# A change to a kernel

A Trainium2 kernel in Tile. Each change is traced through the code before it is run; then its result is given, and at the end why.

## The inputs

From the reference program:

~~~python
D_MODEL = 1024
BATCH = 1
SEQ = 512
DEPTH = 1
EPS = 1e-6
GLA_HEADS = 4
GLA_HDK = 48
GLA_HDV = 96
GLA_DK = GLA_HEADS * GLA_HDK
GLA_DV = GLA_HEADS * GLA_HDV
GLA_LR = 16
GLA_TAU = 16.0
GLA_CHUNK = 64
SB_HEADS = 6
SB_HD = 64
SB_W = SB_HEADS * SB_HD
SB_BLOCK = 128
POOL_WINDOWS = (2, 4, 8, 16)
POOL_GROUPS = 4
POOL_GC = 64
POOL_W = POOL_GROUPS * POOL_GC
POOL_MAX = 16
D_MIX = GLA_DV + SB_W + POOL_W
PROJ_SIZES = (GLA_DK, GLA_DK, GLA_DV, GLA_DV, GLA_LR, SB_W, SB_W, SB_W, POOL_W)
D_PROJ = GLA_DK * 2 + GLA_DV * 2 + GLA_LR + SB_W * 3 + POOL_W
MOE_GROUPS = 4
MOE_EPG = 8
N_EXPERTS = MOE_GROUPS * MOE_EPG
MOE_TOPK = 2
D_EXPERT = 256
PLE_DIM = 256
kernel_name = "hybrid_gla_stickbreak_pool_hmoe"
_drawn_inputs = setup_inputs
def setup_inputs(seed: int = 0) -> dict:
    key = jax.random.key(seed)
    ks = jax.random.split(key, 24)
    L, D = DEPTH, D_MODEL
    nrm = lambda k, shape, s: jax.random.normal(k, shape, jnp.float32) * s
    gain = lambda k, shape: 1.0 + 0.02 * jax.random.normal(k, shape, jnp.float32)
    return {
        "x": nrm(ks[0], (BATCH, SEQ, D), 1.0),
        "p": nrm(ks[1], (DEPTH, BATCH, SEQ, PLE_DIM), 1.0),
        "norm1_g": gain(ks[2], (L, D)),
        "w_in": nrm(ks[3], (L, D, D_PROJ), D ** -0.5),
        "gla_w_lr2": nrm(ks[4], (L, GLA_LR, GLA_DK), GLA_LR ** -0.5),
        "gla_b_lr": nrm(ks[5], (L, GLA_DK), 0.1),
        "gla_norm_g": gain(ks[6], (L, GLA_HDV)),
        "pool_w": nrm(ks[7], (L, POOL_GROUPS, POOL_GC, POOL_GC), POOL_GC ** -0.5),
        "pool_scale": gain(ks[8], (L, POOL_W)),
        "w_out": nrm(ks[9], (L, D_MIX, D), D_MIX ** -0.5),
        "norm2_g": gain(ks[10], (L, D)),
        "router_group_w": nrm(ks[11], (L, D, MOE_GROUPS), D ** -0.5),
        "router_group_b": nrm(ks[12], (L, MOE_GROUPS), 0.01),
        "router_exp_w": nrm(ks[13], (L, D, N_EXPERTS), D ** -0.5),
        "router_exp_b": nrm(ks[14], (L, N_EXPERTS), 0.01),
        "exp_w_gate": nrm(ks[15], (L, N_EXPERTS, D, D_EXPERT), D ** -0.5),
        "exp_w_up": nrm(ks[16], (L, N_EXPERTS, D, D_EXPERT), D ** -0.5),
        "exp_w_down": nrm(ks[17], (L, N_EXPERTS, D_EXPERT, D), D_EXPERT ** -0.5),
        "ple_norm_g": gain(ks[18], (L, D)),
        "ple_gate_w": nrm(ks[19], (L, D, D), D ** -0.5),
        "ple_gate_b": nrm(ks[20], (L, D), 0.01),
        "ple_proj_w": nrm(ks[21], (L, PLE_DIM, D), PLE_DIM ** -0.5),
        "final_norm_g": gain(ks[22], (D,)),
    }
def setup_inputs(seed=0):
    import zlib
    import numpy as np
    out = dict(_drawn_inputs(seed))
    spreads = {}
    factors = {'gla_norm_g': 14.157,
     'pool_scale': 11.63,
     'router_group_b': 8.0,
     'router_exp_b': 18.707,
     'ple_norm_g': 64.0,
     'ple_gate_b': 64.0,
     'final_norm_g': 8.01,
     'norm2_g': 4.388}
    for name, (base, spread) in spreads.items():
        noise = np.random.default_rng([zlib.crc32(name.encode()), seed]).standard_normal(out[name].shape)
        drawn = base * np.exp(spread * noise) if base else spread * noise
        out[name] = __import__('jax').numpy.asarray(drawn.astype(out[name].dtype))
    for name, factor in factors.items():
        out[name] = (out[name] * factor).astype(out[name].dtype)
    return out
~~~

## The kernel

This version passes the check below. Parts that the changes do not touch are left out, as marked.

~~~python
from contextlib import ExitStack, nullcontext
import concourse.bass as bass
import concourse.tile as tile
from concourse import mybir
from concourse._compat import with_exitstack
F32 = mybir.dt.float32
F32R = mybir.dt.float32r
BF = mybir.dt.bfloat16
I32 = mybir.dt.int32
U32 = mybir.dt.uint32
U8 = mybir.dt.uint8
AF = mybir.ActivationFunctionType
ALU = mybir.AluOpType
PSUM = bass.MemoryType.PSUM
P = 128
S = 512
D = 1024
NT = S // P
KC = D // P
EPS = 1e-6
NWP = 5
WO_EARLY = (4, 5, 6, 7)
WO_LATE = (3, 0, 1, 2)
W_IN = (384, 400, 384, 384, 256, 384, 384)
FILL = (8, 3, 0, 1, 0, 1, 0, 1, 0, 1, 1, 1, 4, 2, 2, 2, 9)
PLE = {8: 5, 9: 5, 10: 5, 11: 5, 12: 4, 13: 4, 14: 4}
AHEAD = 3
NR, NL = 4, 9
CLEAR = (7, 8, 9, 10)
CAP = 64
def bcast(ap, parts=P):
    return bass.AP(tensor=ap.tensor, offset=ap.offset, ap=[[0, parts]] + [list(a) for a in ap.ap])
class Banks:
    USES = {"pj": (0, 1, 2), "z": (3, 4, 5, 6), "po": (7,),
            "pe": (0, 1, 2), "gu": (0, 1), "dn": (2, 3), "sc": (4, 5), "s4": (4, 5, 2, 3), "pg": (0, 1, 2, 3),
            "xt": (6,), "ht": (7,), "dp": (2, 3), "z3": (4, 5, 6)}
    def __init__(self, pool):
        self.pool, self.n = pool, {}
    def __call__(self, name, use):
        i = self.n[use] = self.n.get(use, -1) + 1
        banks = self.USES[use]
        return self.pool.tile([P, 512], F32, name=name, tag=f"b{banks[i % len(banks)]}")
def rsqrt_cols(nc, pool, ms, n, tag, K):
    r = pool.tile([P, n], F32, name=tag, tag=tag, bufs=2)
    nc.gpsimd.tensor_tensor(r, ms, K["mhalf"][:, :n], ALU.pow)
    return r
def split(nc, h, l, src):
    nc.scalar.activation(h, src, AF.Copy)
    nc.vector.tensor_tensor(l, src, h.bitcast(F32), ALU.subtract)
def out_proj(nc, K, mixh, mixl, hf, t, ks):
    p = K["ps"]("po", "pj")
    n = 0
    ts_, hs = slice(t * P, (t + 1) * P), slice(hf * 512, hf * 512 + 512)
    for i, k in enumerate(ks):
        for a, b in ((mixh, 0), (mixh, 1), (mixl, 0)):
            nc.tensor.matmul(p, a[k][:, ts_], K["wo"][k][:, b, hs], start=(n == 0), stop=(n == 3 * len(ks) - 1))
            n += 1
        if i < len(ks) - 1:
            yield
    y = K["h1"][t][:, hs]
    nc.vector.tensor_tensor(y, y, p, ALU.add)
    yield
def mixers(ctx, tc, A, K, dbg):
    nc = tc.nc
    V, SC, PE, G = nc.vector, nc.scalar, nc.tensor, nc.gpsimd
    ident, mix, ps = K["ident"], K["mix"], K["ps"]
    sv = mix.tile([P, NT, 512], F32, name="sv", tag="m0")[:, :, :384]
    chunk = {}
    for i, js in ((3, (2, 3)), (1, (4, 5)), (2, (6, 7))):
        m = mix.tile([P, len(js), 2, S], F32R, name="mx", tag=f"m{i}")
# ... lines 71 to 75 left out
    pp = pctx.enter_context(tc.tile_pool(name="proj", bufs=1, side="left"))
    gectx = ExitStack()
    ge = gectx.enter_context(tc.tile_pool(name="ge", bufs=1, side="right"))
    gqT = ge.tile([P, 2, S], F32, name="gqT")
    gkT = ge.tile([P, 2, S], F32, name="gkT")
    gv = ge.tile([P, NT, 384], F32, name="gv")
    gs = ge.tile([P, NT, 384], F32, name="gs")
    sp = ge.tile([P, NT, 256], F32, name="sp")
    ntri = ge.tile([P, P], F32R, name="ntri")
    nones = ge.tile([P, P], F32R, name="nones")
    cum = ge.tile([P, P], F32R, name="cum")
    mask = ge.tile([P, 64], F32, name="mask")
    wlr2 = ge.tile([P, 256], F32, name="wlr2")
    wpool = ge.tile([P, 2, P], F32, name="wpool")
    pcol = ge.tile([P, 5], F32, name="pcol")
    pcorr = ge.tile([P, 2, 16], F32, name="pcorr")
    gng = ge.tile([P, 384], F32, name="gng")
    sbctx = ExitStack()
    sb = sbctx.enter_context(tc.tile_pool(name="sb", bufs=1, side="right"))
    half = lambda name: sb.tile([P, 16 + S], F32, name=name, tag="half", bufs=4)
    sqk = {}
    skl = K["eu"].tile([P, 3, S], F32R, name="skl", tag="u7")
    en = [0]
    def e_tile():
        n, en[0] = en[0] % 6, en[0] + 1
        return (gs, gv)[n // 3].rearrange("p t n -> p (t n)")[:, 512 * (n % 3):512 * (n % 3) + 512]
    def pj():
        return ps("pj", "pj")
    def pz():
        return ps("z", "z")
    xh = [pp.tile([P, S], F32R, name=f"xh{i}") for i in range(KC)]
    xl = [pp.tile([P, S], F32R, name=f"xl{i}") for i in range(KC)]
    g1 = pp.tile([P, KC], F32, name="g1")
    nc.scalar.dma_start(g1, A["norm1_g"])
    wp = []
    zeros = K["eu"].tile([P, 2048], F32, name="zero", tag="u6")
    G.memset(zeros[:, 256:], 0.0)
    def load_w(upto):
        with tc.high_priority() if len(wp) > 3 else nullcontext():
            while len(wp) < min(upto, 28):
                j, k0 = len(wp) // 4, 2 * (len(wp) % 4)
                raw = pp.tile([P, 2, 400], F32, name="wraw", tag="wraw", bufs=3)[:, :, :W_IN[j]]
                got = nc.sync.dma_start(raw, A["w_in"][j][:, k0:k0 + 2, :W_IN[j]])
                if len(wp) in CLEAR:
                    n = 256 * CLEAR.index(len(wp))
                    with tc.issue_after(got.ins):
                        nc.sync.dma_start(K["yd"][n:n + 256, :].rearrange("(p a) n -> p (a n)", a=2), zeros)
                w = pp.tile([P, 2, 2, 400], F32R, name="wp", tag="wp", bufs=NWP)[:, :, :, :W_IN[j]]
                split(nc, w[:, 0], w[:, 1], raw)
                wp.append(w)
    def piece(j, k):
        load_w(4 * j + k // 2 + NWP)
        w = wp[4 * j + k // 2]
        return w[:, 0, k % 2], w[:, 1, k % 2]
    xr = []
    for k in range(KC):
        tag, n = ("half", 4) if k < 7 else ("a", 2)
        xr.append(e_tile() if k < 3 else sb.tile([P, S], F32, name="xr", tag=tag, bufs=n))
        ld = nc.sync.dma_start(xr[k], A["xT"][k])
        if k % 2 == 0:
            load_w(k // 2 + 1)
        SC.activation(xh[k], xr[k], AF.Copy, scale=g1[:, k:k + 1])
        V.scalar_tensor_tensor(xl[k], xr[k], g1[:, k:k + 1], xh[k].bitcast(F32), ALU.mult, ALU.subtract)
    for k in range(KC):
# ... lines 140 to 143 left out
    with tc.issue_after(ld.ins):
        nc.sync.dma_start(ident, A["ident"])
        tri = sb.tile([P, 1280], F32, name="tri", tag="tl", bufs=2)[:, :256]
# ... lines 147 to 153 left out
    onec = pp.tile([P, 1], F32, name="onec")
    V.memset(onec, 1.0)
    ms = pp.tile([P, NT], F32, name="ms")
    rs = pp.tile([P, NT], F32, name="rs")
    R = pp.tile([P, S], F32, name="R")
    def warm(n):
        V.memset(zeros[:, :256], 0.0)
        z = zeros.bitcast(BF)[:, :512]
        p = pj()
        for _ in range(n):
            PE.matmul(p, z[:, :P], z, start=True, stop=True)
    def rms_cols():
        pm = ps("pm", "po")
        for t in range(NT):
            PE.matmul(pm[:, t:t + 1], xr[0][:, t * P:(t + 1) * P], onec, start=True, stop=True)
        V.tensor_scalar(ms, pm[:, :NT], 1.0 / D, EPS, ALU.mult, ALU.add)
        G.tensor_tensor(rs, ms, K["mhalf"][:, :NT], ALU.pow)
    def rms_row():
        pr = ps("pr", "po")
        for t in range(NT):
            PE.transpose(pr[:, t * P:(t + 1) * P], rs[:, t:t + 1].to_broadcast([P, P]), ident)
        SC.activation(R, pr, AF.Copy)
    def proj_T(j, blocks, at={}):
        p = [pj() for _ in blocks]
        n = 0
        for k in range(KC):
            at.get(k, int)()
            wh, wl = piece(j, k)
            for a, b in ((wh, xh), (wh, xl), (wl, xh)):
                for (i, _, _), q in zip(blocks, p):
                    PE.matmul(q, a[:, i * P:(i + 1) * P], b[k], start=(n == 0), stop=(n == 3 * KC - 1))
                n += 1
        def rest():
            for (_, out, scale), q in zip(blocks, p):
                if isinstance(out, list):
                    for i, o in enumerate(out):
                        V.tensor_tensor(o, q[64 * i:64 * i + 64], R[64 * i:64 * i + 64], ALU.mult)
                elif scale is None:
                    V.tensor_tensor(out, q, R, ALU.mult)
                else:
                    V.scalar_tensor_tensor(out, q, scale, R, ALU.mult, ALU.mult)
        return rest
    def proj_tok(j, out, at={}, lr=None):
# ... lines 197 to 210 left out
    def sb_head(h, out):
# ... lines 212 to 214 left out
        th = sb.tile([P, 1280], F32R, name="th", tag="th", bufs=2)
        tl = sb.tile([P, 1280], F32R, name="tl", tag="tl", bufs=2)
        a = out[i0] = sb.tile([P, 1280], F32, name="a", tag="a", bufs=2)
        below = None
        def parts(o, n, t):
            V.tensor_copy(th[:, o:o + n], t[:, :n])
            V.tensor_tensor(tl[:, o:o + n], t[:, :n], th[:, o:o + n].bitcast(F32), ALU.subtract)
# ... lines 222 to 276 left out
    def pool_mix(c, u):
        w = [sb.tile([P, 1280], F32, name="pw", tag=("a", "tl")[c], bufs=2)[:, :16 + S] for _ in range(2)]
# ... lines 279 to 293 left out
        SC.activation(y, p, AF.Copy, scale=pcol[:, 2 + c:3 + c])
        split(nc, mixh[6 + c], mixl[6 + c], y)
    def log_sigmoid(out, x, tmp):
        SC.activation(tmp, x, AF.Abs)
        SC.activation(tmp, tmp, AF.Exp, scale=-1.0)
        SC.activation(tmp, tmp, AF.Ln, bias=1.0)
        V.scalar_tensor_tensor(out, x, 0.0, tmp, ALU.min, ALU.subtract)
    def gate_decay():
        for t in range(NT):
            p = pz()[:, :256]
            r = slice(32 * t, 32 * t + 32)
            PE.matmul(p, lrT[r], wlr2[r], start=True, stop=True)
            log_sigmoid(sp[:, t], p, e_tile()[:, :256])
    def gate_silu(t):
        tmp, sig = (gl.tile([P, 384], F32, name=n, tag=n, bufs=2) for n in ("tmp", "sig"))
        log_sigmoid(sig, gs[:, t, :], tmp)
        SC.activation(sig, sig, AF.Exp)
        G.tensor_tensor(gs[:, t, :], gs[:, t, :], gng, ALU.mult)
        G.tensor_tensor(gs[:, t, :], gs[:, t, :], sig, ALU.mult)
    def qk(j, *which, at={}):
        src = [half("sq")[:, :S] for _ in which]
        out = proj_T(j, [(i, x, 0.125 if kind == "q" else None) for x, (i, kind, c) in zip(src, which)], at)
        def rest():
            out()
            for x, (i, kind, c) in zip(src, which):
                if c not in sqk:
                    sqk[c] = K["eu"].tile([P, 4, S], F32R, name="sqk", tag=f"u{4 + c}")
# ... lines 321 to 365 left out
    for k in WO_EARLY:
        w = K["wo"][k] = K["eu"].tile([P, 2, D], F32R, name="wo", tag=f"u{k}")
        for hf in range(2):
            raw = pp.tile([P, 2, 400], F32, name="wraw", tag="wraw", bufs=3).rearrange("p k n -> p (k n)")[:, :512]
# ... lines 370 to 374 left out
    hp = ctx.enter_context(tc.tile_pool(name="hp", bufs=1, side="left"))
    h1 = K["h1"] = [hp.tile([P, D], F32, name=f"h1_{t}") for t in range(NT)]
# ... lines 377 to 379 left out
    def fill(n):
        for _ in range(n):
            next(parts, None)
    gctx = ExitStack()
    gl = gctx.enter_context(tc.tile_pool(name="gl", bufs=1, side="right"))
    E1 = gl.tile([P, 2, S], F32, name="E1")
    spl, sph = (gl.tile([P, NT, 256], F32R, name="sp2", tag=tag) for tag in ("E2", "E3"))
    kot = sp
    spf = sp.rearrange("p t n -> p (t n)")
    att = [gl.tile([P, NT, 64], F32, name=f"att{h}") for h in range(4)]
    ST = mix.tile([P, 2, 7, 96], F32, name="ST", tag="m0")
    o = gv
    oms = gl.tile([P, NT, 4], F32, name="oms")
# ... lines 393 to 409 left out
    E2, E3 = (gl.tile([P, 2, S], F32, name=tag, tag=tag) for tag in ("E2", "E3"))
# ... lines 411 to 428 left out
    for t in range(NT):
        p = pz()
        for c in range(2):
            PE.transpose(p[:, c * P:(c + 1) * P], E3[:, c, t * P:(t + 1) * P], ident)
        SC.activation(kot[:, t, :], p[:, :256], AF.Copy)
    fill(FILL[1])
    gq2 = [gqT, E3]
    G.memset(E3[:64], 0.0)
    SC.activation(E3[64:], gqT[64:], AF.Copy)
    G.memset(gqT[64:], 0.0)
    for t in range(NT):
# ... lines 440 to 454 left out
    def heads(t):
# ... lines 456 to 461 left out
        for h in range(4):
            for par in range(2):
# ... lines 464 to 466 left out
                PE.matmul(p[64 * par:64 * par + 64, 96 * h:96 * h + 96], gq2[i][:, c, n * 64:n * 64 + 64], ST[:, c, n - 1],
                          start=False, stop=False, skip_group_check=True)
        SC.activation(o[:, t, :], p[:, :384], AF.Copy)
        for h in range(4):
            SC.activation(spf[:, (h % 2) * 96:(h % 2) * 96 + 96], p[:, 96 * h:96 * h + 96], AF.Square, accum_out=oms[:, t, h:h + 1])
# ... lines 472 to 475 left out
    def finish(t):
        p = ps("pt", "z")
        for c in range(3):
            PE.transpose(p[:, c * P:(c + 1) * P], o[:, t, c * P:(c + 1) * P], ident)
        pv = p[:, :384].rearrange("p (c n) -> p c n", c=3)
        ts_ = slice(t * P, (t + 1) * P)
        SC.activation(m[:, :, 0, ts_], pv[:, :2], AF.Copy)
        SC.activation(mixh[2][:, ts_], pv[:, 2], AF.Copy)
        V.tensor_tensor(m[:, :, 1, ts_], pv[:, :2], m[:, :, 0, ts_].bitcast(F32), ALU.subtract)
        V.tensor_tensor(mixl[2][:, ts_], pv[:, 2], mixh[2][:, ts_].bitcast(F32), ALU.subtract)
# ... lines 486 to 488 left out
    m = mix.tile([P, 2, 2, S], F32R, name="mx", tag="m0")
# ... lines 490 to 502 left out
def body(tc, A, out, dbg=None, stage=9):
    nc = tc.nc
    G = nc.gpsimd
    with ExitStack() as ctx:
        K = {}
        per = ctx.enter_context(tc.tile_pool(name="per", bufs=1, side="left"))
        K["mix"] = ctx.enter_context(tc.tile_pool(name="mix", bufs=1, side="right"))
        K["ident"] = per.tile([P, P], F32, name="ident")
        K["mhalf"] = per.tile([P, 16], F32, name="mhalf")
        G.memset(K["mhalf"], -0.5)
        K["eu"] = ctx.enter_context(tc.tile_pool(name="eu", bufs=1, side="left"))
        K["ps"] = Banks(ctx.enter_context(tc.tile_pool(name="ps", bufs=1, space=PSUM)))
        nc.scalar.preload_act_table_set("natural_log_exp_and_others")
        K["dram"] = ctx.enter_context(tc.tile_pool(name="dram", bufs=1, space=bass.MemoryType.DRAM))
        K["yd"] = K["dram"].tile([2 * S, D], F32, name="yd")
# ... lines 518 to 520 left out
def ffn(ctx, tc, A, K, mixh, mixl, out, dbg, stage):
    nc = tc.nc
    V, SC, PE, G = nc.vector, nc.scalar, nc.tensor, nc.gpsimd
    AX = mybir.AxisListType.X
    ident, mix = K["ident"], K["mix"]
    dram, yd = K["dram"], K["yd"]
    ul = ctx.enter_context(tc.tile_pool(name="ul", bufs=1, side="left"))
    cw = ctx.enter_context(tc.tile_pool(name="cw", bufs=1, side="left"))
    mw = ctx.enter_context(tc.tile_pool(name="mw", bufs=1, side="left"))
    ur = ctx.enter_context(tc.tile_pool(name="ur", bufs=1, side="right"))
    h1 = K["h1"]
    ring = [(ul, f"u{i}") for i in range(3, NL)] + [(K["eu"], f"u{k}") for k in WO_EARLY]
    ring += [(ul, "u2")] + [(ur, f"u{i}") for i in range(NR)]
    raw_slots = ring[NL - 4], (ul, "u2")
    wo_slots = [(ul, "u0"), (ul, "u1"), (mix, "m1"), (mix, "m2")]
    ring += wo_slots[:2]
    slot_of = {}
    def unit(dt, shape, slot=None):
        slot = slot or ring.pop(0)
        u = slot[0].tile(shape, dt, name="unit", tag=slot[1])
        slot_of[id(u)] = slot, u
        return u
    def free(*us):
        ring.extend(slot_of[id(u)][0] for u in us)
    def big(n, dt=F32, shape=(P, D)):
        return mw.tile(list(shape), dt, name="big", tag=f"big{n}")
    def xt_half(hf, dt=F32):
        return mw.tile([P, 4, P], dt, name="xT", tag=f"xT{hf}")
    order = ExitStack()
    order.enter_context(tc.manual_schedule(engines={mybir.EngineType.SP}))
    g2c = cw.tile([P, KC], F32, name="g2c")
    rw = cw.tile([P, KC, 36], F32, name="rw", tag="rw")
    rb = mw.tile([P, 36], F32, name="rb")
    cm = cw.tile([P, 3, P], BF, name="cm")
    io = cw.tile([P, 104], F32, name="io")
    g3c = cw.tile([P, KC], F32, name="g3c")
    stri, ones, identb = cm[:, 0], cm[:, 1], cm[:, 2]
    iota32, iota64 = io[:, 0:32], io[:, 32:96]
    cmf = cw.tile([P, 448], F32, name="cmf", tag="cmf")[:, :384]
    ps = K["ps"]
    wo = K["wo"]
    def load_wo():
        raws = [unit(F32, [P, 2, D], slot) for slot in raw_slots]
        for i, k in enumerate(WO_LATE):
            raw = raws[i // 2][:, i % 2]
            nc.sync.dma_start(raw, A["w_out"][k])
            wo[k] = unit(F32R, [P, 2, D], wo_slots[i])
            SC.activation(wo[k][:, 0], raw, AF.Copy)
            (V if i >= 2 else G).tensor_tensor(wo[k][:, 1], raw, wo[k][:, 0].bitcast(F32), ALU.subtract)
    def part(hf, t, ks):
        for _ in out_proj(nc, K, mixh, mixl, hf, t, ks):
            pass
    slab, loads = {}, []
    def load_units(m=96):
        while ring and m and len(slab) < 96:
            n, m = len(slab), m - 1
            n = n - n % 6 + (0, 3, 1, 4, 2, 5)[n % 6]
            slab[n] = unit(F32, [P, 2048])
            loads.append(nc.sync.dma_start(slab[n], A["w_exp"][n // 3, n % 3]).ins)
            if len(loads) > AHEAD:
                tc.add_manual_dep(loads[-1], loads[-1 - AHEAD].name,
                                  mybir.DependencyInfo(mybir.DependencyClass.Sync, mybir.DependencyReason.DATA))
    load_wo()
    load_units(6)
    nc.sync.dma_start(g2c, A["norm2_c"])
    nc.sync.dma_start(rw, A["router_w"])
    nc.sync.dma_start(cmf, A["count_m"])
    nc.sync.dma_start(io, A["iotas"])
    nc.sync.dma_start(g3c, A["ple_norm_c"])
    load_units(3)
    nc.sync.dma_start(rb, bcast(A["router_b"]))
    load_units(2)
    pl_in, eo = [], []
    def ple_load():
        pl_in.extend((big(0), unit(F32, [P, 2, D])))
        nc.sync.dma_start(pl_in[0], A["pT"])
        nc.sync.dma_start(pl_in[1], A["ple_proj_w"])
    def ple_steps():
        pT, pW = pl_in
        for j in range(8):
            t, hf = j // 2, j % 2
            p = ps("pe", "sc")
            for c in range(2):
                for k in range(2):
                    n = hf * 512 + c * 256
                    PE.matmul(p[:, c * 256:c * 256 + 256], pT[:, k * S + t * P:k * S + (t + 1) * P], pW[:, k, n:n + 256],
                              start=(k == 0), stop=(k == 1))
                    if c == k == 1:
                        SC.activation(eo[t // 2][:, t % 2, hf * 512:hf * 512 + 512], p, AF.Copy)
                    yield
    ple_left = ple_steps()
    def ple(n):
        for _ in range(n):
            next(ple_left, None)
    V.tensor_copy(cm.rearrange("p a b -> p (a b)"), cmf)
    V.tensor_tensor(rw, rw, g2c[:, :, None].to_broadcast([P, KC, 36]), ALU.mult)
    tnd = dram.tile([S, D], F32, name="tnd")
    Ab = mw.tile([P, NT, 32], BF, name="Ab")
    pr_ = cw.tile([P, 448], F32, name="pr", tag="cmf")
    posA = pr_[:, :128].rearrange("p (t e) -> p t e", t=NT)
    Rt = pr_[:, 128:].bitcast(BF).rearrange("p (t i c) -> p t i c", t=NT, i=16)
    V.tensor_copy(Rt[:, :, :, 6:8], io[:, 96:104].rearrange("p (t o c) -> p t o c", t=NT, o=1).to_broadcast([P, NT, 16, 2]))
    gp = mw.tile([P, NT, 8], F32, name="gp")
    V.memset(gp, -3.0e38)
    def small(name, n, dt=F32, bufs=2):
        return mw.tile([P, n], dt, name=name, tag=name, bufs=bufs)
    def zt(name):
        return ps(name, "z")
    rt_in, rt_r = {}, {}
    def route_in(t, hf):
        if hf == 0:
            rt_in[t] = small("ms2", 2), {}, ps("pl", "po")
        ms2, hT, pl = rt_in[t]
        hs = slice(hf * 512, hf * 512 + 512)
        p = zt("xt")
        for k in range(4):
            PE.transpose(p[:, k * P:(k + 1) * P], h1[t][:, (4 * hf + k) * P:(4 * hf + k + 1) * P], ident)
        hT[hf] = xt_half(hf)
        SC.activation(hT[hf].rearrange("p k n -> p (k n)"), p, AF.Copy)
        junk = mw.tile([P, 512], BF, name="junk", tag="hidT")
        SC.activation(junk, h1[t][:, hs], AF.Square, accum_out=ms2[:, hf:hf + 1])
    def logits(t, hf):
        ms2, hT, pl = rt_in[t]
        for k in range(4 * hf, 4 * hf + 4):
            PE.matmul(pl[:, :36], hT[hf][:, k % 4], rw[:, k], start=(k == 0), stop=(k == KC - 1))
    def route(t):
# ... lines 647 to 649 left out
        r = rt_r[t] = rsqrt_cols(nc, mw, ms, 1, f"rs2{t}", K)
        tn = big(t % 2)
        SC.activation(tn, h1[t], AF.Copy, scale=r)
        nc.scalar.dma_start(tnd[t * P:(t + 1) * P, :], tn)
        yield
# ... lines 655 to 662 left out
        yield
        gf, oh = small("gf", 1), small("oh4", 4)
        V.tensor_scalar(gf, gi[:, 0:1], 8.0, None, ALU.mult)
        yield
        V.tensor_scalar(oh, iota32[:, 0:32:8], gf, None, ALU.is_equal)
        yield
        pr, ein = small("pr", 32), small("ein", 8)
        V.tensor_tensor(pr.rearrange("p (g e) -> p g e", g=4), lg.rearrange("p (g e) -> p g e", g=4),
                        oh[:, :, None].to_broadcast([P, 4, 8]), ALU.mult)
        yield
        V.tensor_reduce(ein, pr.rearrange("p (g e) -> p e g", g=4), AX, ALU.add)
# ... lines 674 to 687 left out
    def position(t):
        pp = ps("pp", "z3" if t > 1 else "z")
        for j in range(t):
            PE.matmul(pp[:, :32], ones, Ab[:, j], start=(j == 0), stop=False)
        PE.matmul(pp[:, :32], stri, Ab[:, t], start=(t == 0), stop=True)
        V.scalar_tensor_tensor(posA[:, t], Ab[:, t], -1024.0, pp[:, :32], ALU.mult, ALU.add)
# ... lines 694 to 718 left out
    def run(steps, n=99):
        for _ in range(n):
            if next(steps, 0) == 0:
                return False
        return True
    with tc.manual_schedule(engines={mybir.EngineType.PE}):
        for hf in range(2):
            part(hf, 0, WO_LATE[:2])
        for n in range(len(halves) - 1):
            part(halves[n][1], halves[n][0], WO_LATE[2:] if n < 2 else WO_LATE)
            if n >= 2:
# ... lines 730 to 732 left out
            if n >= 2:
                t, hf = halves[n - 2]
                if hf:
                    run(route(t))
                    load_units(2)
                    if t > 0:
                        position(t - 1)
# ... lines 740 to 743 left out
        with tc.manual_schedule(engines={mybir.EngineType.DVE}):
# ... lines 745 to 749 left out
            run(last_part)
        ring.extend(((mix, "m3"), (mix, "m1"), (mix, "m2")))
        for hf in range(2):
            route_in(NT - 1, hf)
# ... lines 754 to 761 left out
    SL = mw.tile([P, 4, 10], F32, name="SL")
    wsl = mw.tile([P, 16], F32, name="wsl")
    idx = mw.tile([P, 16], I32, name="idx")
    idy = mw.tile([P, 16], I32, name="idy")
    xg2 = mix.tile([P, 2, D], F32, name="xg", tag="m0")
# ... lines 767 to 769 left out
    def slot_sums(i, c0, c1):
        p = ps("sl", "ht")
        for t in range(NT):
            PE.matmul(p[:, c0:c1], Dm[i][:, t].rearrange("p e s -> p (e s)"), Rt[:, t, i, c0:c1], start=(t == 0), stop=(t == NT - 1))
        V.tensor_copy(SL[:, i % 4, c0:c1], p[:, c0:c1])
    def one_hot(i, t):
        if t == 0:
            Dm[i] = mw.tile([P, NT, 2, 64], BF, name="Dm", tag="Dm")
        V.tensor_tensor(Dm[i][:, t], iota64[:, None, :].to_broadcast([P, 2, 64]),
                        posA[:, t, 2 * i:2 * i + 2, None].to_broadcast([P, 2, 64]), ALU.is_equal)
    def fetch(i):
        slot_sums(i, 6 if i < 2 else 0, 8 if i < 2 else 10)
        V.scalar_tensor_tensor(idx[:, i:i + 1], SL[:, i % 4, 6:7], 1024.0, SL[:, i % 4, 7:8], ALU.add, ALU.add)
        G.indirect_dma_start(out=xg[i % 2], out_offset=None, in_=tnd,
                             in_offset=bass.IndirectOffsetOnAxis(ap=idx[:, i:i + 1], axis=0),
                             bounds_check=S - 1, oob_is_err=False)
    def slots_of(i):
        for t in range(NT):
            one_hot(i, t)
        fetch(i)
    def slot_weights(i):
        if i < 2:
            slot_sums(i, 0, 10)
        no = small("no", 1)
        V.tensor_tensor(no, SL[:, i % 4, 6:7], SL[:, i % 4, 7:8], ALU.add)
        for e in range(2):
            r = slice(64 * e, 64 * e + 64)
            V.tensor_reduce(wsl[r, i:i + 1], SL[r, i % 4, :6].rearrange("p (c e) -> p e c", e=2)[:, e], AX, ALU.add)
            V.scalar_tensor_tensor(idy[r, i:i + 1], SL[r, i % 4, 8 + e:9 + e], 1024.0, no[r], ALU.add, ALU.add)
    def hot_rms(t):
        for e in range(2):
            V.tensor_scalar(hot[:, t, 64 * e:64 * e + 64], iota64, posA[:, t, e:e + 1], rt_r[t], ALU.is_equal, ALU.mult)
    x0 = []
    def spread(t):
        if t == 0:
            x0.extend(ps("x0", "dp") for _ in range(2))
        for c in range(KC):
            PE.matmul(x0[c // 4][:, c % 4 * P:(c % 4 + 1) * P], h1[t][:, c * P:(c + 1) * P], hot[:, t],
                      start=(t == 0 and c % 4 == 0), stop=(t == NT - 1), skip_group_check=True)
    def gather_T(i, hf):
        xTs[i, hf] = xt_half(hf)
        if i == 0:
            p = x0[hf]
        else:
            p = ps("xt", "dn" if hf else "xt")
            for k in range(4):
                PE.transpose(p[:, k * P:(k + 1) * P], xg[i % 2][:, (4 * hf + k) * P:(4 * hf + k + 1) * P], ident)
        V.tensor_tensor(xTs[i, hf], p.rearrange("p (a b) -> p a b", a=4),
                        g2c[:, 4 * hf:4 * hf + 4, None].to_broadcast([P, 4, P]), ALU.mult)
    hid_, out_, DTs = {}, {}, {}
    def gate_up(i, between):
        w = [[slab[6 * i + 3 * e + j] for j in range(3)] for e in range(2)]
        gu = ps("gu", "gu")
        for k in range(KC):
            for e in range(2):
                PE.matmul(gu[64 * e:64 * e + 64], xTs[i, k // 4][:, k % 4, 64 * e:64 * e + 64], w[e][k // 4][:, 512 * (k % 4):512 * (k % 4) + 512],
                          start=(k == 0), stop=(k == KC - 1))
            if k < KC - 1:
                between(k)
        sg, hid = mw.tile([P, 256], F32, name="sg", tag="hidT"), cw.tile([P, 256], F32, name="hid", tag="rw")
        SC.activation(sg, gu[:, :256], AF.Silu)
        V.scalar_tensor_tensor(hid, sg, wsl[:, i:i + 1], gu[:, 256:], ALU.mult, ALU.mult)
        hid_[i] = w, hid
        between(KC - 1)
    def onehot_T(i):
        pD = ps("pD", "xt").bitcast(BF)[:, :512].rearrange("p (t n) -> p t n", t=NT)
        for t in range(NT):
            PE.transpose(pD[:, t], Dm[i][:, t].rearrange("p e s -> p (e s)"), identb)
        DTs[i] = xt_half(0, F32R)
        SC.activation(DTs[i], pD, AF.Copy)
    def down(i, behind=lambda n: None):
        w, hid = hid_[i]
        pT = ps("ht", "ht")[:, :256].rearrange("p (f n) -> p f n", f=2)
        hT = mw.tile([P, 2, P], F32, name="hidT", tag="hidT")
        for f in range(2):
            PE.transpose(pT[:, f], hid[:, f * P:(f + 1) * P], ident)
        SC.activation(hT, pT, AF.Copy)
        behind(0)
        o = out_[i] = []
        if i < 15:
            o = big(1)
        for hf in range(2):
            dn = ps("dn", "dn")
            for f in range(2):
                for e in range(2):
                    PE.matmul(dn[64 * e:64 * e + 64], hT[:, f, 64 * e:64 * e + 64],
                              w[e][2][:, 1024 * f + 512 * hf:1024 * f + 512 * hf + 512],
                              start=(f == 0), stop=(f == 1))
            if i < 15:
                SC.activation(o[:, 512 * hf:512 * hf + 512], dn, AF.Copy)
                continue
            o2 = big(hf, F32R, (P, 2, 512))
            oh, ol = o2[:, 0], o2[:, 1]
            SC.activation(oh, dn, AF.Copy)
            V.tensor_tensor(ol, dn, oh.bitcast(F32), ALU.subtract)
            o.append((oh, ol))
            behind(1 + hf)
        if i < 15:
            G.indirect_dma_start(out=yd, out_offset=bass.IndirectOffsetOnAxis(ap=idy[:, i:i + 1], axis=0), in_=o, in_offset=None,
                                 bounds_check=2 * S - 1, oob_is_err=False)
    def scatter(j):
        t, hf = j // 2, j % 2
        sc = ps("sc", "sc")
        for q in range(2):
            PE.matmul(sc, DTs[15][:, t], out_[15][hf][q], start=(q == 0), stop=(q == 1))
        y = h1[t][:, 512 * hf:512 * hf + 512]
        V.tensor_tensor(y, y, sc, ALU.add)
    gr, gw = [], {}
    def gate_load(j):
        gr.append(unit(F32, [P, 2, D]))
        nc.sync.dma_start(gr[j], A["ple_gate_w"][:, 2 * j:2 * j + 2])
    def split_gate(k, hf):
        if hf == 0:
            gw[k] = unit(F32R, [P, 2, D])
        hs = slice(hf * 512, hf * 512 + 512)
        raw, h, l = gr[k // 2][:, k % 2, hs], gw[k][:, 0, hs], gw[k][:, 1, hs]
        SC.activation(h, raw, AF.Copy, scale=g3c[:, k:k + 1])
        V.scalar_tensor_tensor(l, raw, g3c[:, k:k + 1], h.bitcast(F32), ALU.mult, ALU.subtract)
        if hf and k % 2:
            free(gr[k // 2])
    order.enter_context(tc.manual_schedule(engines={mybir.EngineType.PE}))
    load_units(1)
    with tc.manual_schedule(engines={mybir.EngineType.DVE}):
        run(steps[0])
        for t in (0, 1):
            hot_rms(t)
        logits(NT - 1, 1)
        run(steps[1], 3)
        position(NT - 2)
# ... lines 899 to 903 left out
        spread(2)
        position(NT - 1)
        hot_rms(NT - 1)
        for t in range(3):
            one_hot(1, t)
        spread(NT - 1)
        for hf in range(2):
            gather_T(0, hf)
        one_hot(1, NT - 1)
    load_units()
    def first():
        with tc.manual_schedule(engines={mybir.EngineType.DVE}):
            fetch(1)
            steps = [weights(t, *chosen[t]) for t in (NT - 2, NT - 1)]
            for w in steps:
                run(w, 1)
            for w in steps:
                run(w)
        with tc.issue_after(K["exp"].ins):
            SC.preload_act_table_set("silu_and_others")
    ov = {}
    def beyond():
        cws = mw.tile([P, NT, 32], F32, name="cws", tag="Dm")
        cwe = cws.rearrange("p t (i e) -> p t i e", e=2)
        V.tensor_tensor(cwe, Rt[:, :, :, 0:2], Rt[:, :, :, 2:4], ALU.add)
        V.tensor_tensor(cwe, cwe, Rt[:, :, :, 4:6], ALU.add)
        V.scalar_tensor_tensor(cws, posA, CAP - 1024.0, cws, ALU.is_ge, ALU.mult)
        om = mw.tile([P, 1], BF, name="om")
        omx = small("omx", 1)
        V.tensor_reduce(omx, cws, mybir.AxisListType.XY, ALU.max)
        V.tensor_scalar(om, omx, 0.0, None, ALU.is_gt)
        ov.update(cws=cws, om=om)
    def count_beyond():
        on = ov["on"] = mw.tile([1, 1], I32, name="on")
        po = ps("pov", "xt")
        PE.matmul(po[:1, :1], ov["om"], ones[:, :1], start=True, stop=True)
        V.tensor_copy(on, po[:1, :1])
    def between(i):
        def go(k):
            if i == 0 and k == 0:
                first()
            if k == (0 if i else KC - 1) and i + 2 < 16:
                slots_of(i + 2)
            if k == 4 and i < 2:
                for t in range(NT):
                    one_hot(i, t)
            if k == (2 if i > 1 else 6):
                slot_weights(i)
            if i == 15 and k == 5:
                onehot_T(i)
            if i == 15 and k == 6:
                beyond()
        return go
    ys = []
    def add_y(t, rs=(0, 1)):
        for r in rs:
            V.tensor_tensor(h1[t], h1[t], ys[t][:, r], ALU.add)
    def load_y(t):
        ys.append(unit(F32, [P, 2, D]))
        nc.sync.dma_start(ys[t], yd.rearrange("(r n) d -> n r d", r=2)[t * P:(t + 1) * P])
    ends = ExitStack()
    for i in range(16):
        if i == 14:
            ends.enter_context(tc.manual_schedule(engines={mybir.EngineType.Activation, mybir.EngineType.DVE}))
        ple(PLE.get(i, 1) - 1)
        gate_up(i, between(i))
        free(*(slab[6 * i + n] for n in (0, 3, 1, 4)))
        if i == 15:
            break
        if i == 6:
            ple_load()
        if i == 7:
            eo += [unit(F32, [P, 2, D]) for _ in range(2)]
        load_units()
        gather_T(i + 1, 1)
        if i in PLE:
            ple(1)
        down(i, lambda n: gather_T(i + 1, 0))
        free(slab[6 * i + 2], slab[6 * i + 5])
        if i == 14:
            free(pl_in[1])
        load_units()
        if i == 14:
            for j in range(2):
                gate_load(j)
            load_y(0)
            for j in range(2, 4):
                gate_load(j)
            rows = mix.tile([P, 2, D], F32, name="rows", tag="m0")
            nc.sync.dma_start(rows[:, 0], bcast(A["ple_gate_b"]))
            for t in range(1, NT):
                load_y(t)
            nc.sync.dma_start(rows[:, 1], bcast(A["final_norm_g"]))
    free(slab[92], slab[95])
    def mean_sq(ms, m):
        if ms is None:
            ms = small("ms", 1)
            V.tensor_scalar(ms, m, 1.0 / D, EPS, ALU.mult, ALU.add)
        else:
            V.scalar_tensor_tensor(ms, m, 1.0 / D, ms, ALU.mult, ALU.add)
        return ms
    hT, rh = {}, {}
    def turn(t, hf):
        if hf == 0:
            hT[t] = unit(F32R, [P, 2, D], slot_of[id(ys[t])][0])
        p = ps("xt", "xt" if hf else "ht")
        for k in range(4):
            PE.transpose(p[:, k * P:(k + 1) * P], h1[t][:, (4 * hf + k) * P:(4 * hf + k + 1) * P], ident)
        hs = slice(hf * 512, hf * 512 + 512)
        SC.activation(hT[t][:, 0, hs], p, AF.Copy)
        return lambda: V.tensor_tensor(hT[t][:, 1, hs], p, hT[t][:, 0, hs].bitcast(F32), ALU.subtract)
    def rms(t):
        m2 = small("pm", 2)
        for hf in range(2):
            SC.activation(junk[:, hf], h1[t][:, hf * 512:hf * 512 + 512], AF.Square, accum_out=m2[:, hf:hf + 1])
        ms = mean_sq(mean_sq(None, m2[:, 0:1]), m2[:, 1:2])
        rh[t] = rsqrt_cols(nc, mw, ms, 1, "rsp", K)
    def prep(t):
        for hf in range(2):
            turn(t, hf)()
        rms(t)
    def gate(t, p, k, hs, ab, start, stop):
        ks = slice(k * P, k * P + P)
        for n, (a, b) in enumerate(ab):
            PE.matmul(p, hT[t][:, a, ks], gw[k][:, b, hs], start=start and n == 0, stop=stop and n == len(ab) - 1)
    def finish(t, pieces, first=lambda j, p, hs: None):
        m, ms, ot = small("lm", 4), None, unit(F32, [P, D], ov_slots[t % 2])
        h3 = [h3s[:, 2 * (t % 2) + hf] for hf in range(2)]
        for j, (hf, c, n, p) in enumerate(pieces):
            hs = slice(hf * 512 + c, hf * 512 + c + n)
            first(j, p, hs)
            g = h3[hf][:, c:c + n]
            V.scalar_tensor_tensor(g, p, rh[t], rows[:, 0, hs], ALU.mult, ALU.add)
            SC.activation(g, g, AF.Sigmoid)
            V.tensor_tensor(g, g, eo[t // 2][:, t % 2, hs], ALU.mult)
            V.tensor_tensor(g, g, h1[t][:, hs], ALU.add)
            SC.activation(junk[:, hf, c:c + n], g, AF.Square, accum_out=m[:, j:j + 1])
            V.tensor_tensor(ot[:, hs], g, rows[:, 1, hs], ALU.mult)
            ms = mean_sq(ms, m[:, j:j + 1])
        r = rsqrt_cols(nc, mw, ms, 1, "rsl", K)
        SC.activation(ot[:, :384], ot[:, :384], AF.Copy, scale=r)
        nc.scalar.dma_start(out[t * P:(t + 1) * P, :384], ot[:, :384])
        V.tensor_scalar(ot[:, 384:], ot[:, 384:], r, None, ALU.mult)
        nc.sync.dma_start(out[t * P:(t + 1) * P, 384:], ot[:, 384:])
    def last(t, at={}):
        def products(j, p, hs):
            for k in range(KC):
                at.get((j, k), int)()
                gate(t, p, k, hs, ((0, 0), (0, 1), (1, 0)), k == 0, k == KC - 1)
        pieces = [(0, 0, 512), (1, 0, 512)] if t < NT - 1 else [(0, 0, 512), (1, 0, 256), (1, 256, 256)]
        finish(t, [(hf, c, n, ps("pg", "pg")[:, :n]) for hf, c, n in pieces], products)
    def tail(sums=None):
        for t in range(NT):
            at = {}
            if t + 1 < NT:
                at[1, 1] = lambda: prep(t + 1)
            if sums and t == 0:
                at[0, 6] = lambda: sums(1)
            if sums and t + 2 < NT:
                at[1, 5] = lambda: sums(t + 2)
            last(t, at)
    def sums(t):
        add_y(t)
        for hf in range(2):
            scatter(2 * t + hf)
    def behind_down(n):
        if n == 0:
            for k in range(3):
                split_gate(k, 0)
            add_y(0, (0,))
        if n == 1:
            add_y(0, (1,))
    down(15, behind_down)
    for hf in range(2):
        scatter(hf)
    split_gate(3, 0)
    lo = [turn(0, hf) for hf in range(2)]
    for f in lo:
        f()
    for k in range(4, KC):
        split_gate(k, 0)
    count_beyond()
    for k in range(KC):
        split_gate(k, 1)
    ov_slots = ring[:4]
    junk, h3s = (unit(F32, shape, slot) for shape, slot in zip(([P, 2, 512], [P, 4, 512]), ring[4:]))
    SC.preload_act_table_set("sigmoid_and_others")
    rms(0)
    tail(sums)
    ends.close()
    order.close()
    n_over = nc.values_load(ov["on"][0:1, 0:1], min_val=0, max_val=P)
    def overflow():
        ocd = dram.tile([32, P, NT], F32, name="ocd")
        for t in range(NT):
            nc.sync.dma_start(ocd.rearrange("e p t -> p e t")[:, :, t], ov["cws"][:, t])
        with tc.For_i(0, 32, 1) as e:
            w = [unit(F32, [P, 2048], ov_slots[j]) for j in range(3)]
            for j in range(3):
                nc.sync.dma_start(w[j], A["w_exp"][bass.ds(e, 1), j].rearrange("o p n -> (o p) n"))
            oc = mw.tile([P, NT], F32, name="oc")
            nc.sync.dma_start(oc, ocd[bass.ds(e, 1)].rearrange("o p n -> (o p) n"))
            for t in range(NT):
                xr = big(0)
                nc.sync.dma_start(xr, tnd[t * P:(t + 1) * P, :])
                xT = [xt_half(hf) for hf in range(2)]
# ... lines 1110 to 1118 left out
                sg, hid = mw.tile([P, 256], F32, name="sg", tag="hidT"), cw.tile([P, 256], F32, name="hid", tag="rw")
# ... lines 1120 to 1122 left out
                hT = mw.tile([P, 2, P], F32, name="hidT", tag="hidT")
                for f in range(2):
                    PE.transpose(pT[:, f], hid[:, f * P:(f + 1) * P], ident)
                SC.activation(hT, pT, AF.Copy)
                for hf in range(2):
                    dn = ps("dn", "dn")
# ... lines 1129 to 1137 left out
def pack(inp):
# ... lines 1139 to 1141 left out
    d = {}
    x = g["x"].reshape(S, D)
    d["x"] = x
    d["xT"] = np.ascontiguousarray(x.T.reshape(KC, P, S))
    cols = lambda v: np.ascontiguousarray(v.reshape(-1, P).T)
    d["norm1_g"] = cols(g["norm1_g"])
    w = g["w_in"][0]
    sizes = (192, 192, 384, 384, 16, 384, 384, 384, 256)
    parts, off = [], 0
    for s in sizes:
        parts.append(w[:, off:off + s])
        off += s
    gq, gk, gvw, gow, glr, sq, sk, svw, pu = parts
    def pad48(a):
        return np.pad(a.reshape(-1, 4, 48), ((0, 0), (0, 0), (0, 16))).reshape(-1, 256)
    blk = lambda a, i: a[:, i * P:(i + 1) * P]
    head = lambda a, h: a[:, 48 * h:48 * h + 48]
# ... lines 1159 to 1163 left out
    for j, c in enumerate(chunks):
        d["w_in"][j, :, :, :W_IN[j]] = np.concatenate(c, 1).reshape(KC, P, W_IN[j]).transpose(1, 0, 2)
    wl = np.zeros((4, 32, 256), f)
    wl[:, :16] = pad48(g["gla_w_lr2"][0])
    wl[:, 16] = pad48(g["gla_b_lr"].reshape(1, 192))[0]
    d["w_lr2"] = wl.reshape(P, 256)
    wp = np.zeros((P, 2, P), f)
    for i in range(4):
# ... lines 1172 to 1174 left out
    win = np.array([2, 4, 8, 16], f)
    wcol = np.repeat(win, 64).reshape(2, P)
    gain = np.where(np.arange(P) % 64 < 48, 48 ** -0.5, 0.0)
    d["pool_cols"] = np.concatenate([(1.0 / wcol).T, cols(g["pool_scale"]), gain[:, None]], 1).astype(f)
    tt = np.arange(1, 17, dtype=f)
    d["pool_corr"] = np.ascontiguousarray((wcol[:, :, None] / np.minimum(tt, wcol[:, :, None])).transpose(1, 0, 2)).astype(f)
    d["gla_g"] = np.tile(g["gla_norm_g"].reshape(-1), 4)
    i = np.arange(P)
    same = (i[:, None] // 64) == (i[None, :] // 64)
    below, chunk = i[:, None] <= i[None, :], same / 16.0
    d["triangles"] = np.concatenate([-(i[:, None] >= i[None, :]).astype(f), (chunk * below).astype(f)], 1)
    d["mask"] = (i[:, None] % 64 <= i[None, :64]).astype(f)
    d["w_out"] = g["w_out"][0].reshape(KC, P, D)
    d["norm2_c"] = cols(g["norm2_g"])
    rw = np.concatenate([g["router_group_w"][0], g["router_exp_w"][0]], 1)
    d["router_w"] = np.ascontiguousarray(rw.reshape(KC, P, 36).transpose(1, 0, 2))
    d["router_b"] = np.concatenate([g["router_group_b"][0], g["router_exp_b"][0]])
    cm = np.ones((P, 3, P), f)
    cm[:, 0] = i[:, None] < i[None, :]
    cm[:, 2] = np.eye(P)
    d["count_m"] = cm.reshape(P, 384)
    io = np.zeros((P, 104), f)
    io[:, :32] = np.arange(32)
    io[:, 32:96] = np.where(np.arange(64) < CAP, np.arange(64) - 1024, 9999)
    for t in range(NT):
        io[:, 96 + 2 * t] = i
        io[:, 97 + 2 * t] = 128 * t - 1024
    d["iotas"] = io
    d["pT"] = np.ascontiguousarray(g["p"][0, 0].T.reshape(2, P, S).transpose(1, 0, 2)).reshape(P, 2 * S)
    d["ple_proj_w"] = np.ascontiguousarray(g["ple_proj_w"][0].reshape(2, P, D).transpose(1, 0, 2))
    d["ple_gate_w"] = np.ascontiguousarray(g["ple_gate_w"][0].reshape(KC, P, D).transpose(1, 0, 2))
    d["ple_gate_b"] = g["ple_gate_b"][0]
    d["ple_norm_c"] = cols(g["ple_norm_g"])
    d["final_norm_g"] = g["final_norm_g"]
    ex = np.empty((32, 3, P, 4, 512), f)
    for n, o in (("exp_w_gate", 0), ("exp_w_up", 256)):
        ex[:, :2, :, :, o:o + 256] = g[n][0].reshape(32, 2, 4, P, 256).transpose(0, 1, 3, 2, 4)
    ex[:, 2] = g["exp_w_down"][0].reshape(32, 2, P, D).transpose(0, 2, 1, 3).reshape(32, P, 4, 512)
    d["w_exp"] = ex.reshape(32, 3, P, 2048)
    d["ident"] = np.eye(P, dtype=f)
    return d
_NAMES = ("x", "p", "norm1_g", "w_in", "gla_w_lr2", "gla_b_lr", "gla_norm_g", "pool_w", "pool_scale", "w_out",
          "norm2_g", "router_group_w", "router_group_b", "router_exp_w", "router_exp_b", "exp_w_gate", "exp_w_up",
          "exp_w_down", "ple_norm_g", "ple_gate_w", "ple_gate_b", "ple_proj_w", "final_norm_g")
def kernel(**inputs):
    import numpy as np
# ... lines 1221 to 1224 left out
    arrays, A = {}, {}
    for n, a in packed.items():
        a = np.ascontiguousarray(a)
        arrays[f"in_{n}_dram"] = a
        A[n] = nc.dram_tensor(f"in_{n}_dram", a.shape, mybir.dt.from_np(a.dtype), kind="ExternalInput").ap()
    out = nc.dram_tensor("out_0_dram", (S, D), F32, kind="ExternalOutput").ap()
    with tile.TileContext(nc, schedule_with_timeline_sim=True) as tc:
        body(tc, A, out)
    r = run_bass_kernel_spmd(nc, [arrays], core_ids=[0])
    return r.results[0]["out_0_dram"].reshape(1, S, D)
~~~

## The check

Each version is built for the chip and then run in the instruction-level simulator with its race detector on. The run must end, and the outputs must be finite and agree with the reference within bounds. A version can fail by a data race, a semaphore race, a deadlock, NaN or inf, wrong values, a read of memory that it has not written, or a refusal by the build. The simulator fills memory that was never written with NaN and refuses most reads of bytes that still belong to an earlier tile. Tile gives a tile its slot at its first write; tiles of one tag take their slots in the order in which the code first writes them, while other ready work may be reordered; a deadlock over slots is found when the kernel is built. The race detector takes semaphore waits and drains, with what follows from them, as order. Queue order serves between TensorE's matmuls and transposes, except in the row-tile case below; on another engine it does not order a compute instruction's write after an earlier compute instruction's read, whatever the distance. It also counts as data races, when nothing orders them, two engines on one PSUM bank and 32-partition quadrant, reads included; two matmuls from different row tiles of one tiling mode into one bank and quadrant; and two Pool instructions in which different Q7 cores both read or both write the same 16 partitions, the cores being counted from each operand's start partition. A wait on an engine's compute instruction covers its earlier compute instructions. Most reads of SBUF or PSUM bytes last written under another tensor's name are refused, padding included.

## Change 1, to the kernel above

~~~diff
--- before.py
+++ after.py
@@ -23,7 +23,8 @@
 WO_LATE = (3, 0, 1, 2)
 W_IN = (384, 400, 384, 384, 256, 384, 384)
 FILL = (8, 3, 0, 1, 0, 1, 0, 1, 0, 1, 1, 1, 4, 2, 2, 2, 9)
-PLE = {8: 5, 9: 5, 10: 5, 11: 5, 12: 4, 13: 4, 14: 4}
+PLE = (5, 1, 1, 1, 1, 1, 1, 1, 1, 1, 1, 2, 2, 2, 2)
+PLE_LAST = (2, 3, 3)
 AHEAD = 3
 NR, NL = 4, 9
 CLEAR = (7, 8, 9, 10)
@@ -590,7 +591,7 @@
     load_units(3)
     nc.sync.dma_start(rb, bcast(A["router_b"]))
     load_units(2)
-    pl_in, eo = [], []
+    pl_in, eo, kept = [], [], []
     def ple_load():
         pl_in.extend((big(0), unit(F32, [P, 2, D])))
         nc.sync.dma_start(pl_in[0], A["pT"])
@@ -606,8 +607,13 @@
                     PE.matmul(p[:, c * 256:c * 256 + 256], pT[:, k * S + t * P:k * S + (t + 1) * P], pW[:, k, n:n + 256],
                               start=(k == 0), stop=(k == 1))
                     if c == k == 1:
-                        SC.activation(eo[t // 2][:, t % 2, hf * 512:hf * 512 + 512], p, AF.Copy)
+                        kept.append((t, hf, p))
+                        ple_out()
                     yield
+    def ple_out():
+        while kept and kept[0][0] // 2 < len(eo):
+            t, hf, p = kept.pop(0)
+            SC.activation(eo[t // 2][:, t % 2, hf * 512:hf * 512 + 512], p, AF.Copy)
     ple_left = ple_steps()
     def ple(n):
         for _ in range(n):
@@ -858,8 +864,9 @@
             if i < 15:
                 SC.activation(o[:, 512 * hf:512 * hf + 512], dn, AF.Copy)
                 continue
-            o2 = big(hf, F32R, (P, 2, 512))
-            oh, ol = o2[:, 0], o2[:, 1]
+            if hf == 0:
+                o2 = unit(F32R, [P, 4, 512])
+            oh, ol = o2[:, 2 * hf], o2[:, 2 * hf + 1]
             SC.activation(oh, dn, AF.Copy)
             V.tensor_tensor(ol, dn, oh.bitcast(F32), ALU.subtract)
             o.append((oh, ol))
@@ -876,17 +883,17 @@
         V.tensor_tensor(y, y, sc, ALU.add)
     gr, gw = [], {}
     def gate_load(j):
-        gr.append(unit(F32, [P, 2, D]))
-        nc.sync.dma_start(gr[j], A["ple_gate_w"][:, 2 * j:2 * j + 2])
+        gr.append(unit(F32, [P, 4, 512]))
+        nc.sync.dma_start(gr[j], A["ple_gate_w"][j])
     def split_gate(k, hf):
         if hf == 0:
             gw[k] = unit(F32R, [P, 2, D])
         hs = slice(hf * 512, hf * 512 + 512)
-        raw, h, l = gr[k // 2][:, k % 2, hs], gw[k][:, 0, hs], gw[k][:, 1, hs]
+        raw, h, l = gr[2 * hf + k // 4][:, k % 4], gw[k][:, 0, hs], gw[k][:, 1, hs]
         SC.activation(h, raw, AF.Copy, scale=g3c[:, k:k + 1])
         V.scalar_tensor_tensor(l, raw, g3c[:, k:k + 1], h.bitcast(F32), ALU.mult, ALU.subtract)
-        if hf and k % 2:
-            free(gr[k // 2])
+        if k % 4 == 3:
+            free(gr[2 * hf + k // 4])
     order.enter_context(tc.manual_schedule(engines={mybir.EngineType.PE}))
     load_units(1)
     with tc.manual_schedule(engines={mybir.EngineType.DVE}):
@@ -910,6 +917,7 @@
         for hf in range(2):
             gather_T(0, hf)
         one_hot(1, NT - 1)
+    ple_load()
     load_units()
     def first():
         with tc.manual_schedule(engines={mybir.EngineType.DVE}):
@@ -949,6 +957,9 @@
                     one_hot(i, t)
             if k == (2 if i > 1 else 6):
                 slot_weights(i)
+            if k == 3:
+                free(slab[6 * i], slab[6 * i + 3])
+                load_units()
             if i == 15 and k == 5:
                 onehot_T(i)
             if i == 15 and k == 6:
@@ -960,39 +971,34 @@
             V.tensor_tensor(h1[t], h1[t], ys[t][:, r], ALU.add)
     def load_y(t):
         ys.append(unit(F32, [P, 2, D]))
-        nc.sync.dma_start(ys[t], yd.rearrange("(r n) d -> n r d", r=2)[t * P:(t + 1) * P])
+        nc.gpsimd.dma_start(ys[t], yd.rearrange("(r n) d -> n r d", r=2)[t * P:(t + 1) * P])
     ends = ExitStack()
     for i in range(16):
         if i == 14:
             ends.enter_context(tc.manual_schedule(engines={mybir.EngineType.Activation, mybir.EngineType.DVE}))
-        ple(PLE.get(i, 1) - 1)
         gate_up(i, between(i))
-        free(*(slab[6 * i + n] for n in (0, 3, 1, 4)))
+        free(slab[6 * i + 1], slab[6 * i + 4])
         if i == 15:
             break
-        if i == 6:
-            ple_load()
-        if i == 7:
-            eo += [unit(F32, [P, 2, D]) for _ in range(2)]
+        if i in (3, 7):
+            eo.append(unit(F32, [P, 2, D]))
+            ple_out()
         load_units()
+        if i == 0:
+            ple(PLE[0])
         gather_T(i + 1, 1)
-        if i in PLE:
-            ple(1)
+        if i > 0:
+            ple(PLE[i])
         down(i, lambda n: gather_T(i + 1, 0))
         free(slab[6 * i + 2], slab[6 * i + 5])
-        if i == 14:
-            free(pl_in[1])
         load_units()
         if i == 14:
-            for j in range(2):
-                gate_load(j)
-            load_y(0)
-            for j in range(2, 4):
+            for t in range(NT):
+                load_y(t)
+            for j in range(4):
                 gate_load(j)
             rows = mix.tile([P, 2, D], F32, name="rows", tag="m0")
             nc.sync.dma_start(rows[:, 0], bcast(A["ple_gate_b"]))
-            for t in range(1, NT):
-                load_y(t)
             nc.sync.dma_start(rows[:, 1], bcast(A["final_norm_g"]))
     free(slab[92], slab[95])
     def mean_sq(ms, m):
@@ -1074,10 +1080,14 @@
         if n == 1:
             add_y(0, (1,))
     down(15, behind_down)
+    ple(PLE_LAST[0])
     for hf in range(2):
         scatter(hf)
     split_gate(3, 0)
+    ple(PLE_LAST[1])
     lo = [turn(0, hf) for hf in range(2)]
+    ple(PLE_LAST[2])
+    free(pl_in[1])
     for f in lo:
         f()
     for k in range(4, KC):
@@ -1085,8 +1095,8 @@
     count_beyond()
     for k in range(KC):
         split_gate(k, 1)
-    ov_slots = ring[:4]
-    junk, h3s = (unit(F32, shape, slot) for shape, slot in zip(([P, 2, 512], [P, 4, 512]), ring[4:]))
+    ov_slots = ring[:3]
+    junk, h3s = (unit(F32, shape, slot) for shape, slot in zip(([P, 2, 512], [P, 4, 512]), ring[3:]))
     SC.preload_act_table_set("sigmoid_and_others")
     rms(0)
     tail(sums)
@@ -1202,7 +1212,7 @@
     d["iotas"] = io
     d["pT"] = np.ascontiguousarray(g["p"][0, 0].T.reshape(2, P, S).transpose(1, 0, 2)).reshape(P, 2 * S)
     d["ple_proj_w"] = np.ascontiguousarray(g["ple_proj_w"][0].reshape(2, P, D).transpose(1, 0, 2))
-    d["ple_gate_w"] = np.ascontiguousarray(g["ple_gate_w"][0].reshape(KC, P, D).transpose(1, 0, 2))
+    d["ple_gate_w"] = np.ascontiguousarray(g["ple_gate_w"][0].reshape(2, 4, P, 2, 512).transpose(3, 0, 2, 1, 4)).reshape(4, P, 4, 512)
     d["ple_gate_b"] = g["ple_gate_b"][0]
     d["ple_norm_c"] = cols(g["ple_norm_g"])
     d["final_norm_g"] = g["final_norm_g"]
~~~

### Trace

1. The diff, hunk by hunk.
 - `PLE` becomes a tuple indexed by `i`, and `PLE_LAST = (2, 3, 3)` is new.
 - `kept` and `ple_out` defer the copy from the "pe" PSUM tiles (use "sc", tags b4 and b5) into `eo`.
 - `down(15)` puts `o2` in one ring unit instead of `big(hf)`.
 - `gate_load`, `split_gate` and `pack` re-lay `ple_gate_w` as (4, P, 4, 512), freed at `k % 4 == 3`.
 - `ple_load` moves ahead of the expert loop.
 - `between` frees `slab[6 * i]` and `slab[6 * i + 3]` at k = 3 and loads more units.
 - `load_y` moves to the gpsimd queue. `eo` units are taken at i = 3 and 7. The load order at i = 14 changes.
 - `ple(PLE_LAST[...])` calls stand around `scatter` and `turn`, then `free(pl_in[1])`.
 - `ov_slots` shrinks to three slots.

2. Gate weight layout. The source row is `(4a + b) * 128 + p` and the column is `512 * hf + n`. `reshape(2, 4, P, 2, 512)` gives axes (a, b, p, hf, n), and `transpose(3, 0, 2, 1, 4)` gives (hf, a, p, b, n). The first axis of the result is 2hf + a. The read `gr[2 * hf + k // 4][:, k % 4]` selects a = k // 4 and b = k % 4. For k = 0, k = 5 and k = 7 the indices are right. Each tile is 4 * 512 * 4 = 8192 bytes, like the other units. This closes.

3. Are slabs freed too early at k = 3? `gate_up` reads `w[e][k // 4]`, and `between(k)` runs after the matmuls of k. At k = 3 the trips 0 to 3 have issued, and these alone read `slab[6i]` and `slab[6i+3]`. Tile makes the next tile's write wait for the readers. The later free names 6i+1 and 6i+4 only, so nothing is freed twice. This closes.

4. Ring at the end. The ring has 17 slots, plus the three mix slots, for 20. After i = 14 the held units are slabs 90 to 95 (6), `eo` (2) and `pl_in[1]` (1), leaving 11. Four `ys` and four `gr` leave 3. During i = 15 slots 90, 93, 91, 94, 92 and 95 come back, making 9. `behind(0)` takes three for `gw[0..2]`, `o2` takes the slot of 90, and `gw[3]` takes 93. Then gr0 and the pl slot are freed, `gw[4..7]` take 91, 94, 92 and 95, and gr1, gr2 and gr3 follow. The ring is gr0, pl, gr1, gr2, gr3. `ring[:3]` and `ring[3:]` give three and two, as wanted. `overflow` reads `ov_slots[j]` for j below 3. This closes.

5. `big(0)` now holds pT from before i = 0. The printed later users take `big(1)` for i < 15, `o2` has left that tag, and `xr = big(0)` in `overflow` comes after the last read. `weights` is partly left out and cannot be judged. No fault is shown.

6. `load_y` on gpsimd is a plain copy, DRAM to SBUF, same dtype. It reads `yd` after the indirect writes to `yd`, a dependency that Tile turns into semaphore waits. Queue order alone would not do, as the Trainium skill (DMA: Bandwidth & Descriptors) says, but the wait on the completion does.

7. Deferred copies, early part. Each `next` of `ple_steps` runs one matmul, and four make one j. At i = 0 five steps finish j = 0 and start j = 1 on the other "sc" bank. `kept` holds j = 0 because `eo` is empty. Steps at i = 1, 2, 3 reach 8. At i = 3 `eo.append` and `ple_out()` come before step 8, so j = 0 is copied, then j = 1 at step 8. j = 2 starts at i = 4, when its bank has a copy already emitted. At i = 13 step 20 ends j = 4, with t = 2, and `eo[1]` exists since i = 7. The other printed users in the loop are "gu" 0-1, "dn" 2-3, "xt" 6 and "ht" 7. This part closes.

8. How many steps in all? `PLE` is 5, then ten ones, then four twos: 5 + 10 + 8 = 23 over i = 0 to 14. `PLE_LAST` adds 8, for 31. The generator has 8 * 4 = 32 matmuls. The passing dictionary gave 4 * 5 + 3 * 4 = 32. Step 32 (t = 3, hf = 1, c = 1, k = 1) never runs, and with it the copy into `eo[1][:, 1, 512:1024]`. `finish(3, ...)` reads those bytes in the product with `eo[t // 2][:, t % 2, hs]`. They are unwritten under that tile. This is a fault at run time, if the build gets there.

9. Tail banks. After `down(15)` the count is 23. `ple(2)` runs step 24, which ends j = 5 and copies it, and step 25, the first matmul of j = 6. Step 25 calls `ps("pe", "sc")` and first-writes a tile on one of b4 and b5. Call that bank X. Its remaining accesses are steps 26 to 28 and the Activation copy at step 28.

10. `scatter(0)` then takes the other bank, whose j = 5 tile has been copied. `scatter(1)` takes `ps("sc", "sc")` again, and two banks alternate, so it is X whatever the counter's parity. Is X free by then? The pool has `bufs=1`, so the first write of this new tile needs the j = 6 tile released, and release depends on all of its accessors. Steps 26 to 28 are emitted by `ple(PLE_LAST[1])`, after both scatters.

11. Can the scheduler put steps 26 to 28 first? `order.enter_context(tc.manual_schedule(engines={mybir.EngineType.PE}))` is open until `order.close()`, past `tail`. TensorE keeps the code's order, so the matmul of `scatter(1)` must precede step 26. It waits on a release that needs step 28 and its copy, and those stand behind it. The cycle has no exit on any schedule. Even at 24 steps beforehand, two steps would leave j = 6 half done across the scatters, so the miscount does not decide this.

12. Weighing. The slot cycle on the "sc" bank between the j = 6 tile and `scatter(1)` is certain and is found while the kernel is built. The missing thirty-second step would be a read of unwritten `eo` bytes, but only in a run. The forecast is a deadlock over the PSUM slot at build time.

Verdict before the run: it deadlocks (chance of passing: 3 in 100).

### Result

The version deadlocked.

~~~text
DeadlockException: Deadlock detected!
Tile sc_4044 (needed by I-4045, InstMatmult from kernel.py::881) is waiting for a slot of tag 'b4' of pool 'ps' (bufs=1); all of that tag's slots are held by pe_4038.
If the tiles on a line above must be live at the same time, raise bufs= for their tag or give some of them another tag.
  line 1241, in kernel: with tile.TileContext(nc, schedule_with_timeline_sim=True) as tc:
~~~

## Trying a fix

Steps 9 to 11 found it: `pe_4038` is the half-done j = 6 tile on `b4`, `sc_4044` the tile of `scatter(1)`, and I-4045 its matmul at line 881. `PLE_LAST` must end j = 5 before the scatters and supply step 8's missing thirty-second step.

~~~diff
--- before.py
+++ after.py
@@ -25,5 +25,5 @@
 FILL = (8, 3, 0, 1, 0, 1, 0, 1, 0, 1, 1, 1, 4, 2, 2, 2, 9)
 PLE = (5, 1, 1, 1, 1, 1, 1, 1, 1, 1, 1, 2, 2, 2, 2)
-PLE_LAST = (2, 3, 3)
+PLE_LAST = (1, 4, 4)
 AHEAD = 3
 NR, NL = 4, 9
~~~

With 23 steps from the loop, one more ends j = 5. Both scatters then find copied banks, and the two fours run j = 6 and j = 7 whole, so 32 steps fill `eo` and all reads of `pl_in[1]` precede its free. No slot or byte is added. The risk is a fault that the deadlock hid: `big(0)` now holds pT through the loop, beside left-out lines, and the `yd` reads moved to gpsimd. Chance of passing: 85 in 100.

The patched version passed the check.

The run confirms that the counts 1, 4 and 4 pass; the patched version was not run on a chip. The patch cures the fault. It gives up only the early second step before the scatters. "`PLE_LAST` must end j = 5 before the scatters" names only part of the need: the counts 2, 3 and 3 ended j = 5 there too, at step 24, and deadlocked because step 25 had begun j = 6. The first count must leave no tile half done whose bank the scatters take. No run tested the missing step alone, nor `big(0)` or the gpsimd `load_y` apart from the rest.

## Why change 1 failed

The code and the message give the deciding rule: with `bufs=1` a PSUM slot is released only after all accesses of its tile, and TensorE, under `manual_schedule`, cannot pass an instruction that waits for it. Before the change the dictionary placed all 32 steps at i = 8 to 14, so every "pe" tile was finished before the first scatter.

On a chip. The build stops while the instructions are being ordered, so no program exists and nothing reaches a chip.

The trace in hindsight. The forecast of a deadlock at build time was right. Steps 9 to 11 decided it, and the message fixes the bank called X as b4.

Step 8's second fault, 31 steps of 32 with `eo[1][:, 1, 512:1024]` left unwritten, holds by arithmetic but was not run. The patched version does not have it, since 23 + 9 = 32.

The patched version keeps the gate layout, the ring order, the free at k = 3 and the gpsimd `load_y`, so the check found no fault in what steps 2 to 6 looked at. Step 5 left `weights` open because its lines are partly left out; the check found no fault there either.

To carry over. When a generator's matmuls are spread among other work under a fixed TensorE order, add up its steps at each point where another tile takes a bank of the same rotation: the last matmul of the earlier tile on that same bank must stand before that point. A half-done tile on another bank does no harm if its steps end before its own bank comes round. Check too that the steps reach at least the generator's full length.
